# A change to a kernel

A Trainium2 kernel in raw Bass. Each change is traced through the code before it is run; then its result is given, and at the end why.

## The inputs

From the reference program:

~~~python
D_MODEL = 1024
BATCH = 1
SEQ = 256
DEPTH = 2
GRID_W = 64
CTX_LEN = 256
N_MIXERS = 4
Q_BLOCK = 128
ROPE_BASE = 10000.0
EPS = 1e-6
ADA_CHUNKS = 6
RET_HEADS = 4
RET_DK = D_MODEL // RET_HEADS
RET_DV = 2 * RET_DK
RET_CHUNK = 128
DIFF_HEADS = 8
DIFF_DH = D_MODEL // (2 * DIFF_HEADS)
DIFF_DV = 2 * DIFF_DH
NA_HEADS = 16
NA_DH = D_MODEL // NA_HEADS
NA_WIN_H = 8
NA_WIN_W = 16
MLA_HEADS = 16
MLA_Q_RANK = 256
MLA_KV_RANK = 128
MLA_NOPE = 64
MLA_ROPE = 32
MLA_V = 64
MLA_QK = MLA_NOPE + MLA_ROPE
FFN_HIDDEN = -(-8 * D_MODEL // (3 * 256)) * 256
HEAD_DIM = 64
ROT_DIM = HEAD_DIM // 4
ROPE_THETA = 500000.0
A_Q_HEADS = 8
A_KV_HEADS = 2
A_WINDOW = 128
B_GROUPS = ((128, 1), (512, 4), (2048, 16))
N_B_GROUPS = 3
B_HEADS_PER_GROUP = 4
D_FF = 4 * D_MODEL
PLE_DIM = 256
N_BRANCHES = 2
LN_EPS = 1e-5
DEEPNORM_ALPHA = (2 * DEPTH) ** 0.25
DEEPNORM_BETA = (8 * DEPTH) ** -0.25
A_Q_W = A_Q_HEADS * HEAD_DIM
A_KV_W = A_KV_HEADS * HEAD_DIM
B_W = B_HEADS * HEAD_DIM
def setup_inputs(seed=0):
    out = dict(first_inputs(seed))
    for name, value in second_inputs(seed + 1).items():
        if name != "x":
            out[name + "_2"] = value
    return out
def setup_inputs(seed=0):
    import zlib
    import numpy as np
    out = dict(_drawn_inputs(seed))
    spreads = {}
    factors = {'ret_norm_g': 8.0,
     'diff_q_norm_g': 8.0,
     'diff_k_norm_g': 8.0,
     'diff_lambda': 8.0,
     'diff_subln_g': 28.014,
     'b_gate_2': 8.0,
     'a_sink_2': 59.026,
     'w_branch_a_2': 3.319,
     'w_branch_b_2': 4.367,
     'b_ple_gate_2': 5.841}
    for name, (base, spread) in spreads.items():
        noise = np.random.default_rng([zlib.crc32(name.encode()), seed]).standard_normal(out[name].shape)
        drawn = base * np.exp(spread * noise) if base else spread * noise
        out[name] = __import__('jax').numpy.asarray(drawn.astype(out[name].dtype))
    for name, factor in factors.items():
        out[name] = (out[name] * factor).astype(out[name].dtype)
    return out
~~~

## The kernel

This version passes the check below. Parts that the changes do not touch are left out, as marked.

~~~python
import math
from contextlib import ExitStack
import concourse.bass as bass
from concourse import mybir
F32 = mybir.dt.float32
F32R = mybir.dt.float32r
ALU = mybir.AluOpType
ACT = mybir.ActivationFunctionType
AX = mybir.AxisListType
P = 128
D = 1024
KD = D // P
SEQ = 256
EPS = 1e-6
LN_EPS = 1e-5
RH, RDK, RDV = 4, 256, 512
# ... lines 17 to 21 left out
RAW_SLOTS = 4
SPLIT_SLOTS = 4
UNIT = 2048
# ... lines 25 to 28 left out
C_RS = C_SZ + 256
C_SEL = C_RS + 512
# ... lines 31 to 37 left out
C_HELD = C_DC
# ... lines 39 to 41 left out
def layer_steps():
    steps = [("S0", 2), ("S1", 2), ("S2", 2), ("S3", 2), ("G0", 1), ("S4", 2), ("S5", 2)]
    steps += [(f"G{i}", 1) for i in range(1, 8)]
    steps += [("BA0", 1), ("BA1", 1), ("PL", 1), ("BB", 1), ("O", 4), ("PG", 4)]
    steps += [(f"U{i}", 1) for i in range(4)] + [("D0", 2)]
    for g in range(1, 5):
        steps += [(f"U{2 * g + 2}", 1), (f"U{2 * g + 3}", 1), (f"D{g}", 2)]
# ... lines 49 to 70 stand in the diff
    for hf in range(2):
        for n, tiles in (("q", 2), ("k", 4), ("v", 4)):
            steps += [(f"{n}{hf}", t) for t in range(tiles)]
    for j, (name, t) in enumerate(steps):
        last = j + 1 == len(steps) or steps[j + 1][0] != name
        full.append(("unit_used", FIRST_END[name + "b"]) if last else ("f_full", 1 + sum(f[0] == "f_full" for f in full)))
# ... lines 77 to 116 stand in the diff
            if u < U1:
                pair.append(turn[m % 3])
                pair_free.append(FIRST_END["e4" if m < 2 else "e5"] if m < 3 else u - 2)
# ... lines 120 to 123 left out
RAW_OF, RAW_FILL, RAW_BEFORE, PAIR_OF, PAIR_FREE = slots()
class Side:
    def __init__(self):
        self.split = self.loaded = 0
# ... lines 128 to 130 left out
    def next(self, name, n=1):
        self.seen[name] = self.count(name) + n
# ... lines 133 to 140 stand in the diff
    ctx = ExitStack()
    with ctx:
        at_byte = [16512]
        def sb(name, shape, dt=F32, word=None):
            o = at_byte[0] if word is None else word
            n = 4 * math.prod(shape[1:])
            if word is None:
                at_byte[0] += n
                assert at_byte[0] <= 229344
            return nc.alloc_sbuf_tensor_at(name, shape, dt, offset=o, align_bytes=4)
# ... lines 151 to 154 left out
        raw = sb("raw", [P, RAW_SLOTS, UNIT])
# ... lines 156 to 160 left out
        big_at = at_byte[0]
# ... lines 162 to 171 left out
        SPLIT_HI = [w_hi[:, 0, :], w_hi[:, 1, :], w2_hi[:, :], w3_hi[:, :]]
        SPLIT_LO = [w_lo[:, 0, :], w_lo[:, 1, :], w2_lo[:, :], w3_lo[:, :]]
        const = sb("const", [P, C_HELD])
        cols = sb("cols", [P, 161])
        mod = sb("mod", [P, 2, 48, 2])
        ones = sb("ones", [P, P])
        dec = sb("dec", [P, 5, 8])
        lam = sb("lam", [P, 4])
        st = sb("st", [P, 176])
        ps = ctx.enter_context(nc.psum_tensor("ps", [P, 8, 512], F32))
        names = ["unit_used", "hi_ready", "lo_ready", "out_stored", "const_in", "vec_in", "x_in", "dec_in",
# ... lines 183 to 190 stand in the diff
                 "f_read1", "f_sq", "sq_read", "n_var", "n_rt", "n_ready", "k_turned", "k_read", "d_scored",
                 "d_max", "d_exp", "d_mixed", "d_turned", "d_read", "o_full2", "o_read2", "o_sq2", "o_var2",
# ... lines 193 to 197 left out
                 "ln_var", "ln_rstd"]
# ... lines 199 to 208 stand in the diff
            v = arena[:, a:a + n]
            if len(dims) == 2:
                v = v.rearrange("p (a b) -> p a b", a=dims[0])
            if len(dims) == 3:
                v = v.rearrange("p (a b c) -> p a b c", a=dims[0], b=dims[1])
            return v
        def big(t, a, *dims):
# ... lines 216 to 220 left out
                v = v.rearrange("p (a b c) -> p a b c", a=dims[0], b=dims[1])
# ... lines 222 to 228 stand in the diff
        def xm(m, c):
            return at(xm_word(m, c), 256)
# ... lines 231 to 262 left out
        def bank(n, k=1):
            return ps[:, n:n + k, :].rearrange("p b n -> p (b n)")
# ... lines 265 to 267 left out
        def kpn(w):
            return w.rearrange("(k p) n -> p k n", p=P)
# ... lines 270 to 272 left out
        def _(sp):
            s = Side()
            def load(view, n, part):
                u = s.loaded
# ... lines 277 to 286 stand in the diff
            def by_k(w, k0, nk, c0, n):
                b = [0, nk // 2, nk]
                load(lambda d, j: d.rearrange("p (k n) -> p k n", k=nk)[:, b[j]:b[j + 1], :], nk * n,
                     lambda j: kpn(w)[:, k0 + b[j]:k0 + b[j + 1], c0:c0 + n])
            def pair(w, c0, gap):
                load(lambda d, j: d.rearrange("p (k g n) -> p k g n", k=KD, g=2)[:, :, j, :], UNIT,
                     lambda j: kpn(w)[:, :, c0 + j * gap:c0 + j * gap + P])
            def part(w, k0, c0, gap):
# ... lines 295 to 314 stand in the diff
                if h:
                    for k0 in (0, 4):
                        part(w, k0, h * RDK, RH * RDK)
# ... lines 318 to 355 left out
                def strip(c):
                    for k0 in (0, 4):
                        by_k(wi, k0, 4, c * 512, 512)
# ... lines 359 to 398 left out
            for t in range(2):
                sp.wait_ge(sem["x_tile"], 2 + 4 * 2 - 1 + t)
                sp.dma_start(out[0].rearrange("(t p) n -> p t n", p=P)[:, t, :], X2[:, t, :]).then_inc(sem["out_stored"], 16)
            sp.wait_ge(sem["out_stored"], 32)
        @block.gpsimd
        def _(pool):
# ... lines 405 to 432 stand in the diff
            fetch(const[:, C2_D:C2_D + C_MA - C_DC], A["table"][:, C_DC:C_MA], sem["const2_in"])
            fetch(const[:, C2_GAIN:C2_GAIN + 64], bcast(A["diff_q_norm_g"], 64), sem["const2_in"])
            fetch(const[:, C2_GAIN + 64:C2_GAIN + 128], bcast(A["diff_k_norm_g"], 64), sem["const2_in"])
            for i in range(2):
                pool.wait_ge(sem["x_tile"], 4 * i + 2)
                fetch(MA[:, :], A["table"][:, C_MA:C_MA + 512], sem["mask_a"])
                fetch(SINK[:, :], bcast(A["a_sink_2"][i:i + 1, :], 8), sem["sink_in"])
                pool.wait_ge(sem["s_read"], 6 * i + 2)
                fetch(PIN, A["p_2"][i, 0].rearrange("(t p) n -> p t n", p=P), sem["p_in"])
                pool.wait_ge(sem["t_full"], 6 * i + 4)
                fetch(MB[:, :], A["table"][:, C_MB:C_MB + 1024], sem["mask_b"])
                pool.wait_ge(sem["s_full"], 6 * i + 6)
                fetch(LNG[:, :], bcast(A["ln1_g_2"][i:i + 1, :], 1024), sem["ln1_in"])
                fetch(LNB[:, :], bcast(A["ln1_b_2"][i:i + 1, :], 1024), sem["ln1_in"])
                fetch(BPLE[:, :], bcast(A["b_ple_gate_2"][i:i + 1, :], 1024), sem["bple_in"])
                pool.wait_ge(sem["x_tile"], 4 * i + 4)
                fetch(LNG[:, :], bcast(A["ln2_g_2"][i:i + 1, :], 1024), sem["ln2_in"])
                fetch(LNB[:, :], bcast(A["ln2_b_2"][i:i + 1, :], 1024), sem["ln2_in"])
        @block.scalar
        def _(act):
            s = Side()
            def split(n):
# ... lines 455 to 470 stand in the diff
                act.drain()
            def ahead4(name):
                split(FIRST_END[name] + 4)
                act.drain()
            def row(b, a, n):
                if n >= 4:
                    act.wait_ge(sem["ada_used"], 2 * (n - 3))
                act.activation(at(a, 512), bank(b), ACT.Copy).then_inc(sem["row_ready"], 1)
            def modulate(d, shift, scale, m, c0, src):
# ... lines 480 to 485 stand in the diff
            act.wait_ge(sem["dec_abs"], s.next("dec_abs"))
# ... lines 487 to 523 stand in the diff
            def on_hi(h):
                act.wait_ge(sem["ot_mul"], h + 1)
                act.activation(big_hi[:, h * 2048:(h + 1) * 2048], GT.rearrange("p a b -> p (a b)"), ACT.Copy).then_inc(sem["on_hi"], 1)
# ... lines 527 to 548 left out
                    act.wait_ge(sem["on_lo"], h)
# ... lines 550 to 576 left out
                    i.then_inc(sem["sq_ready"], 1)
            def rms(m):
                act.wait_ge(sem["rv_ready"], s.next("rv_ready"))
                act.activation(st[:, 8 + 2 * m:10 + 2 * m], st[:, 4 + 2 * m:6 + 2 * m], ACT.Sqrt).then_inc(sem["rs_ready"], 1)
# ... lines 581 to 585 left out
                act.wait_ge(sem["xt_full"], s.next("xt_full"))
# ... lines 587 to 592 left out
                act.wait_ge(sem["xt_full"], s.next("xt_full"))
# ... lines 594 to 642 left out
            act.wait_ge(sem["xt_full"], s.next("xt_full"))
# ... lines 644 to 672 left out
            def d_exp(h):
                act.wait_ge(sem["d_max"], h + 1)
                a = 4 * (h % 2)
                for m in range(4):
                    i = act.activation(dp(h)[:, m, :], bank(m), ACT.Exp, scale=DDH ** -0.5,
                                       bias=st[:, 104 + a + m:105 + a + m], accum_out=st[:, 112 + a + m:113 + a + m])
# ... lines 679 to 702 left out
            act.wait_ge(sem["xt_full"], s.next("xt_full"))
# ... lines 704 to 787 left out
                    i.then_inc(sem["sq_ready"], 1)
            def tile_rms(t):
                act.wait_ge(sem["rv_ready"], s.next("rv_ready"))
                act.activation(st[:, 8 + t:9 + t], st[:, 4 + t:5 + t], ACT.Sqrt).then_inc(sem["rs_ready"], 1)
            def tile_modulated(t, b):
                act.wait_ge(sem["xt_full"], s.next("xt_full"))
                for c in range(KD):
                    i = act.activation(at(6144 + 1024 * t, 8, P)[:, c, :], bank(b, 2)[:, c * P:(c + 1) * P], ACT.Identity,
                                       bias=mod[:, 1, 24 + c, 0:1], scale=mod[:, 1, 32 + c, 0:1])
                    if c % 4 == 3:
                        i.then_inc(sem["xm_ready"], 1)
# ... lines 799 to 826 left out
            def layer(l):
                base = FIRST_UNITS + l * LAYER_UNITS
                def used(name):
                    act.wait_ge(sem["unit_used"], base + AFTER[name])
                def ahead(name, n=4):
                    split(base + AFTER[name] + n)
                    act.drain()
# ... lines 834 to 860 left out
                def exponentials_b():
                    act.wait_ge(sem["s_max"], s.next("s_max"))
                    pb = PB.rearrange("p g (q n) -> p g q n", q=2)
                    for q in range(2):
                        e = act.activation(pb[:, :, q, :], pb[:, :, q, :], ACT.Exp, scale=0.125,
                                           bias=st[:, 100 + q:101 + q], accum_out=st[:, 104 + q:105 + q])
# ... lines 867 to 1009 left out
        def _(dve):
# ... lines 1011 to 1013 left out
            ts = dve.tensor_scalar
            def flat(v):
                return v.rearrange("p a b -> p (a b)")
            def split(n):
# ... lines 1018 to 1034 stand in the diff
                drain()
            def ahead4(name):
                split(FIRST_END[name] + 4)
                drain()
            stt = dve.scalar_tensor_tensor
            dve.memset(const[:, C_SZ:C_SZ + 256], 0.0).then_inc(sem["sz_set"], 1)
# ... lines 1041 to 1050 left out
            ts(ones_in, ones_in, 1.0, None, ALU.add).then_inc(sem["cols_read"], 1)
# ... lines 1052 to 1073 left out
            ts(dec[:, 2, :], x, 256.0, None, ALU.mult).then_inc(sem["dec_ready"], 1)
# ... lines 1075 to 1077 left out
            drain()
# ... lines 1079 to 1095 stand in the diff
                hi, low = (v[:, c0:c0 + 4, m * 256:(m + 1) * 256] for v in (hT_hi, hT_lo))
                dve.tensor_copy(hi, src)
                drain()
                lo(low, src, hi).then_inc(sem["h_part"], 1)
# ... lines 1100 to 1110 stand in the diff
            def value_norm(h):
# ... lines 1112 to 1122 left out
                dve.reciprocal(st[:, 4:8], st[:, 4:8]).then_inc(sem["var_ready"], 1)
                dve.wait_ge(sem["rstd_ready"], h + 1)
# ... lines 1125 to 1134 left out
            def on_lo(h):
                dve.wait_ge(sem["on_hi"], h + 1)
                lo(big_lo[:, h * 2048:(h + 1) * 2048], flat(GT), big_hi[:, h * 2048:(h + 1) * 2048]).then_inc(sem["on_lo"], 1)
# ... lines 1138 to 1205 left out
                dve.wait_ge(sem["sq_ready"], s.next("sq_ready"))
# ... lines 1207 to 1211 left out
                dve.reciprocal(v, v).then_inc(sem["rv_ready"], 1)
            def normed(m):
                dve.wait_ge(sem["rs_ready"], s.next("rs_ready"))
                for t in (2 * m, 2 * m + 1):
                    i = ts(at(XNB[t], 1024), X4[:, t, :], st[:, 8 + t:9 + t], None, ALU.mult)
                i.then_inc(sem["xn_ready"], 1)
# ... lines 1218 to 1245 left out
            ahead("o2")
# ... lines 1247 to 1253 stand in the diff
            mod_cols(6, *EXTRA[13])
# ... lines 1255 to 1364 left out
            def d_mix(h):
# ... lines 1366 to 1369 left out
                sums = st[:, 112 + a:116 + a].rearrange("p (q m) -> p q m", m=2)
# ... lines 1371 to 1483 left out
                dve.wait_ge(sem["sq_ready"], s.next("sq_ready"))
# ... lines 1485 to 1489 left out
                dve.reciprocal(v, v).then_inc(sem["rv_ready"], 1)
            def tile_normed(t):
                dve.wait_ge(sem["rs_ready"], s.next("rs_ready"))
                ts(at(4096 + 1024 * t, 1024), X2[:, t, :], st[:, 8 + t:9 + t], None, ALU.mult).then_inc(sem["xn_ready"], 1)
            def tile_split(t, c0):
                dve.wait_ge(sem["xm_ready"], s.next("xm_ready"))
# ... lines 1496 to 1499 left out
                lo(low, src, hi).then_inc(sem["h_part"], 1)
# ... lines 1501 to 1566 left out
            def layer(l):
                base = FIRST_UNITS + l * LAYER_UNITS
                def used(name):
                    dve.wait_ge(sem["unit_used"], base + AFTER[name])
                def ahead(name, n=4):
                    split(base + AFTER[name] + n)
                    drain()
# ... lines 1574 to 1638 left out
                def normalise_b():
                    p4 = PB.rearrange("p g (q n) -> p g q n", q=2)
                    drain()
                    dve.wait_ge(sem["s_exp"], s.next("s_exp"))
                    dve.reciprocal(st[:, 108:110], st[:, 104:106])
                    drain()
                    for q in range(2):
                        j = ts(p4[:, :, q, :], p4[:, :, q, :], st[:, 108 + q:109 + q], None, ALU.mult)
                    j.then_inc(sem["s_ready"], 1)
# ... lines 1648 to 1676 left out
                    dve.wait_ge(sem["unit_used"], base)
# ... lines 1678 to 1730 left out
                pv_lo_a(1)
# ... lines 1732 to 1739 stand in the diff
                normalise_b()
# ... lines 1741 to 1743 left out
                copied(6)
# ... lines 1745 to 1753 stand in the diff
                ahead("BA0")
# ... lines 1755 to 1759 left out
                branch_a(2, 20)
# ... lines 1761 to 1773 stand in the diff
                    else:
# ... lines 1775 to 1778 left out
                    op(gs(2 * i), gs(2 * i), gs(8 + 2 * i), ALU.add).then_inc(sem["mix_ready"], 1)
                def mix_lo(i):
                    dve.wait_ge(sem["mix_hi"], s.next("mix_hi"))
                    c = slice(i * 512, (i + 1) * 512)
                    stt(out=big_lo[:, c], in0=gs(2 * i), scalar=0.5, in1=big_hi[:, c].bitcast(F32), op0=ALU.mult, op1=ALU.subtract).then_inc(sem["mix_lo"], 1)
                branch_b(0)
                for i in range(1, 4):
# ... lines 1786 to 1791 stand in the diff
                split(base + AFTER["O"] + 2)
                x_lo(0, 6)
                split(base + AFTER["O"] + 3)
# ... lines 1795 to 1798 left out
                def gate_in(t):
                    op(PGT[:, t, :], bank(2 + 2 * t, 2), BPLE, ALU.add).then_inc(sem["gl_ready"], 1)
# ... lines 1801 to 1834 left out
                    dve.wait_ge(sem["unit_used"], base + LAYER_UNITS)
# ... lines 1836 to 1839 left out
        def _(pe):
# ... lines 1841 to 1845 left out
            def used(i):
                i.then_inc(sem["unit_used"], 1)
            def hT(k):
# ... lines 1849 to 1853 left out
            def turn(out, src):
# ... lines 1855 to 1880 stand in the diff
            def strip(b, name, x, k0, nk, ks, first, last, tiles=range(4)):
                w = unit(name, nk)
                for k in ks:
                    for t in tiles:
                        xs = [v[:, t * P:(t + 1) * P] for v in x(k0 + k)]
                        i = product(bank(b + t), xs, [v[:, k, :] for v in w], first and k == 0, last and k == nk - 1)
                return i
# ... lines 1888 to 1891 left out
            pe.wait_ge(sem["ident_in"], 16)
            pe.wait_ge(sem["vec_in"], 96)
            turn(bank(7)[:, 0:P], vec[:, :])
            turn(bank(7)[:, P:P + 33], vec2[0:33, :]).then_inc(sem["cols_full"], 1)
            pe.wait_ge(sem["silu_c"], 1)
            def x_turned(t):
                pe.wait_ge(sem["xn_ready"], s.next("xn_ready"))
                if t >= 2:
                    pe.wait_ge(sem["xt_read"], t - 1)
# ... lines 1901 to 1925 stand in the diff
                pe.wait_ge(sem["sc_read"], h + 1)
# ... lines 1927 to 1997 left out
                pe.wait_ge(sem["xn_ready"], s.next("xn_ready"))
# ... lines 1999 to 2001 left out
                i.then_inc(sem["xt_full"], 1)
# ... lines 2003 to 2029 left out
            pe.wait_ge(sem["on_lo"], RH)
# ... lines 2031 to 2055 left out
                pe.wait_ge(sem["h_part"], 6)
# ... lines 2057 to 2061 left out
                pe.wait_ge(sem["h_part"], 8)
# ... lines 2063 to 2129 left out
            def f_tile(n):
                name, t = F_STEPS[n]
                pe.wait_ge(f_read[n % 2], n // 2)
                last = n + 1 == len(F_STEPS) or F_STEPS[n + 1][0] != name
# ... lines 2134 to 2141 left out
            pe.wait_ge(sem["h_part"], 9)
            f_part(0, "q0a", 0, 0)
            used(f_part(1, "q0a", 0, 1))
            pe.wait_ge(sem["h_part"], 10)
# ... lines 2146 to 2157 left out
            pe.wait_ge(sem["h_part"], 12)
# ... lines 2159 to 2278 left out
                pe.wait_ge(sem["xn_ready"], s.next("xn_ready"))
                for c in range(KD):
                    i = turn(bank(b, 2)[:, c * P:(c + 1) * P], at(4096 + 1024 * t, 1024)[:, c * P:(c + 1) * P])
                i.then_inc(sem["xt_full"], 1)
# ... lines 2283 to 2292 left out
                            pe.wait_ge(sem["h_part"], 15 if k == 0 else 16)
# ... lines 2294 to 2342 left out
            def layer(l):
                base = FIRST_UNITS + l * LAYER_UNITS
# ... lines 2345 to 2351 stand in the diff
                        xs = [v[:, t * P:(t + 1) * P] for v in x(k0 + k)]
                        i = product(dst, xs, [v[:, k, :] for v in w], start and k == 0, stop and k == nk - 1)
                    return i
                def chunk(dst, w, j, x, nk):
                    for k in range(nk):
                        i = product(dst, [v[:, k, j * P:(j + 1) * P] for v in w], x(k), k == 0, k == nk - 1)
                    return i
# ... lines 2359 to 2363 left out
                def strip(name, t, b, signal=None):
                    for j in range(2):
                        w = unit(name, j, 4)
                        i = tile_rows(bank(b), t, w, h2, 4 * j, 4, j == 0, j == 1)
                        if t == 1:
                            used(i)
                    if t == 0:
                        i.then_inc(sem["in_half"], 1)
# ... lines 2372 to 2616 left out
def table():
# ... lines 2618 to 2628 left out
    for a, quarter, c0, s0, width in ((0, 64, C_RC, C_RS, 256), (0, 16, C_DC, C_DS, 64)):
        for tb in range(2):
            pos = tb * P + p
            parts = [rotation(q, 10000.0, quarter, 1) for q in (pos // 64, pos % 64)]
# ... lines 2633 to 2661 left out
    A = {n: nc.dram_tensor(n, a.shape, mybir.dt.from_np(a.dtype), kind="ExternalInput").ap() for n, a in arrays.items()}
# ... lines 2663 to 2665 left out
~~~

## The check

Each version is built for the chip and then run in the instruction-level simulator with its race detector on. The run must end, and the outputs must be finite and agree with the reference within bounds. A version can fail by a data race, a semaphore race, a deadlock, NaN or inf, wrong values, a read of memory that it has not written, or a refusal by the build. The simulator fills memory that was never written with NaN and refuses most reads of bytes that still belong to an earlier tile.

## Change 1, to the kernel above

~~~diff
--- before.py
+++ after.py
@@ -49,22 +49,21 @@
     steps += [(f"U{i}", 1) for i in range(12, 16)] + [("D5", 2), ("DQ", 4)]
     return steps
 def first_units():
-    out = [("A0", 2, UNIT, True), ("A2", 2, UNIT, True), ("qa0", 1, UNIT, False)]
-    out += [("A1", 2, UNIT, True), ("A3", 2, UNIT, True), ("qb0", 1, UNIT, False)]
+    out = []
     for h in range(RH):
-        out += [(f"{n}{h}", 1, UNIT, False) for n in (("qa", "qb") if h else ()) + ("g0", "g1", "va", "vb")]
-    out += [(f"o{j}", 1, UNIT, False) for j in range(8)]
-    out += [(f"u{c}", 1, UNIT, False) for c in range(14)]
-    out += [("d0", 1, UNIT, False), ("d1", 1, UNIT, False), ("d2", 1, 1536, False), ("u14", 1, UNIT, False)]
-    out += [("d3", 1, UNIT, False), ("d4", 1, UNIT, False), ("d5", 1, 1536, False)]
-    out += [(f"u{c}", 1, UNIT, False) for c in range(15, 22)]
-    out += [(f"e{j}", 1, 1536 if j in (2, 5) else UNIT, False) for j in range(6)]
-    out += [(f"{n}{hf}{k}", 1, UNIT, False) for hf in range(2) for n in "qkv" for k in "ab"]
-    out += [(f"r{j}", 1, UNIT, False) for j in range(4)]
+        out += [(f"{n}{h}", UNIT) for n in ("qa", "qb", "g0", "g1", "va", "vb")]
+    out += [(f"o{j}", UNIT) for j in range(8)]
+    out += [(f"u{c}", UNIT) for c in range(14)]
+    out += [("d0", UNIT), ("d1", UNIT), ("d2", 1536), ("u14", UNIT)]
+    out += [("d3", UNIT), ("d4", UNIT), ("d5", 1536)]
+    out += [(f"u{c}", UNIT) for c in range(15, 22)]
+    out += [(f"e{j}", 1536 if j in (2, 5) else UNIT) for j in range(6)]
+    out += [(f"{n}{hf}{k}", UNIT) for hf in range(2) for n in "qkv" for k in "ab"]
+    out += [(f"r{j}", UNIT) for j in range(4)]
     for first, last, w in ((0, 8, 0), (8, 12, 2), (12, 16, 4), (16, 22, 6)):
-        out += [(f"f{c}", 1, UNIT, False) for c in range(first, last)]
-        out += [(f"w{w}", 1, UNIT, False), (f"w{w + 1}", 1, UNIT, False)]
-    out += [(f"w{j}", 1, 1024 if j % 2 else UNIT, False) for j in range(8, 12)]
+        out += [(f"f{c}", UNIT) for c in range(first, last)]
+        out += [(f"w{w}", UNIT), (f"w{w + 1}", UNIT)]
+    out += [(f"w{j}", 1024 if j % 2 else UNIT) for j in range(8, 12)]
     return out
 def projections():
     steps, full, norm = [], [], []
@@ -77,40 +76,29 @@
         norm.append(None if name[0] == "v" else sum(k is not None for k in norm))
     return steps, full, norm
 NAMED = first_units()
-FIRST_END = {name: sum(n for _, n, _, _ in NAMED[:i + 1]) for i, (name, _, _, _) in enumerate(NAMED)}
-FIRST_AT = {name: FIRST_END[name] - n for name, n, _, _ in NAMED}
-NAMED_UNITS = sum(n for _, n, _, _ in NAMED)
+FIRST_AT = {name: i for i, (name, _) in enumerate(NAMED)}
+FIRST_END = {name: i + 1 for i, (name, _) in enumerate(NAMED)}
+FRONT = (0, 2, 1, 3)
 EXTRA = [(0, n) for n in range(4, 12)] + [(1, n) for n in range(12)]
 F_STEPS, F_FULL, F_NORM = projections()
-FIRST_UNITS = NAMED_UNITS
+FIRST_UNITS = len(NAMED)
 LAYER_STEPS = layer_steps()
 LAYER_UNITS = sum(n for _, n in LAYER_STEPS)
 AFTER = {name: sum(n for _, n in LAYER_STEPS[:i + 1]) for i, (name, _) in enumerate(LAYER_STEPS)}
 TOTAL_UNITS = FIRST_UNITS + 2 * LAYER_UNITS
 D0, U1 = FIRST_AT["q0a"], FIRST_AT["r0"]
-def unsplit():
-    out = [False] * TOTAL_UNITS
-    for name, n, _, whole in NAMED:
-        for u in range(FIRST_AT[name], FIRST_END[name]):
-            out[u] = whole
-    return out
-WHOLE = unsplit()
-SPLIT_UNITS = [u for u in range(TOTAL_UNITS) if not WHOLE[u]]
-SPLIT_NO = [sum(not w for w in WHOLE[:u]) for u in range(TOTAL_UNITS)]
-ORDER = [name for name, _, _, whole in NAMED if not whole]
 def slots():
     raw, fill, before, pair, pair_free, seen, held = [], [], [], [], [], {}, {}
     for u in range(TOTAL_UNITS):
-        r = u % 4 if u < 8 else 1 + (u - 8) % 3
+        r = 1 + u % 3
         raw.append(r)
         seen[r] = seen.get(r, 0) + 1
         fill.append(seen[r])
         before.append(held.get(r))
         held[r] = u
-        n = SPLIT_NO[u]
         if u < D0:
-            pair.append(n % 2)
-            pair_free.append(SPLIT_UNITS[n - 2] + 1 if n >= 2 else 0)
+            pair.append(u % 2)
+            pair_free.append(max(0, u - 1))
         else:
             turn = (pair[FIRST_AT["e4"]], 3, pair[FIRST_AT["e5"]], 2)
             m, j = u - D0, u - U1
@@ -133,8 +121,8 @@
         return self.seen[name]
 def sizes():
     out = [UNIT] * TOTAL_UNITS
-    for name, _, m, _ in NAMED:
-        out[FIRST_END[name] - 1] = m
+    for name, m in NAMED:
+        out[FIRST_AT[name]] = m
     return out
 SIZES = sizes()
 def build(nc, A, out):
@@ -183,8 +171,8 @@
                  "lam_in", "const2_in", "mask_a", "mask_b", "sink_in", "p_in", "ln1_in", "ln2_in", "bple_in",
                  "ones_set", "silu_c", "dec_abs", "dec_exp", "dec_ready", "lam_arg", "lam_exp", "x_ready",
                  "sq_ready", "rv_ready", "rs_ready", "xn_ready", "roped", "mask_arg", "mask_exp", "var_ready",
-                 "rstd_ready", "on_hi", "on_lo", "ident_in", "sel_in", "sz_set", "cols_full", "cols_read",
-                 "xt_full", "xt_read", "xm_ready", "h_part", "ada_in", "ada_used", "row_ready", "at_full",
+                 "rstd_ready", "on_hi", "on_lo", "ident_in", "sz_set", "cols_full", "cols_read",
+                 "xt_full", "xt_read", "xm_ready", "h_part", "front_used", "xc_in", "ada_used", "row_ready", "at_full",
                  "mod_ready", "qk_read", "g_read", "qkt_full", "qkt_read", "sc_full", "sc_read", "v_read",
                  "rpv_full", "on_ready", "ot_full", "ot_mul", "rg_full", "rg_read", "xa_read", "x0_ready",
                  "tile_full", "gm_ready", "diag_ready", "silu_ready", "hid_hi", "hid_lo", "f_full", "f_read0",
@@ -199,10 +187,11 @@
         sem = {n: ctx.enter_context(nc.semaphore(n)) for n in names}
         f_read = [sem["f_read0"], sem["f_read1"]]
         p_read = [sem["p_read0"], sem["p_read1"]]
-        unit_in = [ctx.enter_context(nc.semaphore(f"unit_in{r}")) for r in range(RAW_SLOTS)]
+        unit_in = {r: ctx.enter_context(nc.semaphore(f"unit_in{r}")) for r in range(1, RAW_SLOTS)}
+        front_in = [ctx.enter_context(nc.semaphore(f"front_in{j}")) for j in range(8)]
+        ada_in = [ctx.enter_context(nc.semaphore(f"ada_in{j}")) for j in range(3)]
         ident = const[:, C_IDENT:C_IDENT + P]
         dist = const[:, C_DIST:C_DIST + 384]
-        select = const[:, C_SEL:C_SEL + 2]
         def at(a, *dims):
             n = math.prod(dims)
             assert a + n <= ARENA
@@ -222,7 +211,11 @@
             return v
         X4, XN4 = at(0, 4, 1024), at(4096, 4, 1024)
         vec, vec2, lvec = at(8192, 128), at(8320, 128), at(8448, 256)
-        XT, XNB = at(0, 8, 512), (4096, 6144, 5120, 7168)
+        XTL, XTC, XNB = at(9984, 8, 256), at(0, 8, 256), (4096, 6144, 5120, 7168)
+        FRONT_IN = [sb(f"front{j}", [P, 4, 512], F32, big_at + 4 * UNIT * j)[:, :, :] for j in range(8)]
+        EXTRA_IN = [FRONT_IN[3], FRONT_IN[7], raw[:, 0, :].rearrange("p (k n) -> p k n", k=4)]
+        def extra_at(e):
+            return (e % 3, e // 3 + 1) if e < 24 else (2, e - 15)
         SZ = const[:, C_SZ:C_SZ + 256].rearrange("p (k m) -> p k m", k=KD)
         def xm_word(m, c):
             return (4096 if c < 4 else 6144) + m * 1024 + (c % 4) * 256
@@ -277,10 +270,8 @@
                 assert n == SIZES[u], (u, n, SIZES[u])
                 r = RAW_OF[u]
                 v = RAW_BEFORE[u]
-                if v is not None and WHOLE[v]:
-                    sp.wait_ge(sem["unit_used"], v + 1)
-                elif v is not None:
-                    sp.wait_ge(sem["lo_ready"], SPLIT_NO[v] + 1)
+                if v is not None:
+                    sp.wait_ge(sem["lo_ready"], v + 1)
                 for j in range(2):
                     sp.dma_start(view(raw[:, r, 0:n], j), part(j)).then_inc(unit_in[r], 16)
                 s.loaded += 1
@@ -295,20 +286,16 @@
                 load(lambda d, j: d.rearrange("p (k g n) -> p k g n", k=4, g=2)[:, :, j, :], UNIT,
                      lambda j: kpn(w)[:, k0:k0 + 4, c0 + j * gap:c0 + j * gap + 256])
             sp.dma_start(const[:, 0:P], A["table"][:, 0:P]).then_inc(sem["ident_in"], 16)
-            sp.dma_start(vec[96:104], A["c"][0].rearrange("(j n) -> j n", n=P)).then_inc(sem["vec_in"], 16)
-            sp.dma_start(vec[104:112], A["c_ctx"].rearrange("(j n) -> j n", n=P)).then_inc(sem["vec_in"], 16)
-            sp.dma_start(vec[0:96], A["ada_b"].rearrange("a (j n) -> (a j) n", n=P)).then_inc(sem["vec_in"], 16)
-            sp.dma_start(vec[112:128], A["ret_norm_g"][0].rearrange("(j n) -> j n", n=P)).then_inc(sem["vec_in"], 16)
-            sp.dma_start(vec2[0:32], A["b_gate_2"].rearrange("a (j n) -> (a j) n", n=P)).then_inc(sem["vec_in"], 16)
-            sp.dma_start(vec2[32:33], A["diff_subln_g"]).then_inc(sem["vec_in"], 16)
-            def modulation(n):
+            def modulation(j):
                 for k0 in (0, 4):
-                    by_k(A["ada_w"][0], k0, 4, n * 512, 512)
+                    f = 2 * j + k0 // 4
+                    for k in (0, 2):
+                        sp.dma_start(FRONT_IN[f][:, k:k + 2, :], kpn(A["ada_w"][0])[:, k0 + k:k0 + k + 2, FRONT[j] * 512:(FRONT[j] + 1) * 512]).then_inc(front_in[f], 16)
             w = A["ret_w_in"][0]
             modulation(0)
+            modulation(1)
+            part(w, 0, 0, RH * RDK)
             modulation(2)
-            part(w, 0, 0, RH * RDK)
-            modulation(1)
             modulation(3)
             part(w, 4, 0, RH * RDK)
             for h in range(RH):
@@ -405,28 +392,28 @@
             s = Side()
             def fetch(dst, src, name):
                 pool.dma_start(dst, src).then_inc(name, 16)
+            fetch(X4[:, 0:2, :], A["x"][0].rearrange("(t p) n -> p t n", p=P), sem["x_in"])
+            fetch(X4[:, 2:4, :], A["ctx"][0].rearrange("(t p) n -> p t n", p=P), sem["xc_in"])
             pool.memset(ones[:], 1.0).then_inc(sem["ones_set"], 1)
             fetch(dec[:, 0, :], bcast(A["ret_decay_logit"].rearrange("a b c -> a (b c)"), 8), sem["dec_in"])
             fetch(lvec[:, :], bcast(A["diff_lambda"].rearrange("a b c -> a (b c)"), 256), sem["lam_in"])
-            fetch(const[:, C_SEL:C_SEL + 2], A["table"][:, C_SEL:C_SEL + 2], sem["sel_in"])
-            def load_x():
-                fetch(X4[:, 0:2, :], A["x"][0].rearrange("(t p) n -> p t n", p=P), sem["x_in"])
-                fetch(X4[:, 2:4, :], A["ctx"][0].rearrange("(t p) n -> p t n", p=P), sem["x_in"])
-            load_x()
             fetch(const[:, C_DIST:C_SZ], A["table"][:, C_DIST:C_SZ], sem["const_in"])
             fetch(const[:, C_RS:C_SEL], A["table"][:, C_RS:C_SEL], sem["const_in"])
             def modulation(e):
                 d, n = EXTRA[e // 2]
                 k0 = 4 * (e % 2)
-                if e:
-                    pool.wait_ge(sem["ada_used"], e)
-                else:
-                    pool.wait_ge(sem["unit_used"], FIRST_END["qa0"])
-                fetch(raw[:, 0, :].rearrange("p (k n) -> p k n", k=4), kpn(A["ada_w"][d])[:, k0:k0 + 4, n * 512:(n + 1) * 512], sem["ada_in"])
+                if e == 0:
+                    pool.wait_ge(sem["front_used"], 4)
+                if e == 2:
+                    pool.wait_ge(sem["xm_ready"], 4)
+                if e >= 3:
+                    pool.wait_ge(sem["ada_used"], e - 2 if e < 24 else e)
+                fetch(EXTRA_IN[extra_at(e)[0]], kpn(A["ada_w"][d])[:, k0:k0 + 4, n * 512:(n + 1) * 512], ada_in[extra_at(e)[0]])
             for e in range(25):
                 modulation(e)
             pool.wait_ge(sem["ot_full"], RH)
-            load_x()
+            fetch(X4[:, 0:2, :], A["x"][0].rearrange("(t p) n -> p t n", p=P), sem["x_in"])
+            fetch(X4[:, 2:4, :], A["ctx"][0].rearrange("(t p) n -> p t n", p=P), sem["xc_in"])
             for e in range(25, 2 * len(EXTRA)):
                 modulation(e)
             pool.wait_ge(sem["ada_used"], 2 * len(EXTRA))
@@ -455,16 +442,15 @@
                 while s.split < min(n, TOTAL_UNITS):
                     u = s.split
                     m = SIZES[u]
-                    if not WHOLE[u]:
-                        act.wait_ge(unit_in[RAW_OF[u]], 32 * RAW_FILL[u])
-                        if PAIR_FREE[u] > 0:
-                            act.wait_ge(sem["unit_used"], PAIR_FREE[u])
-                        act.activation(SPLIT_HI[PAIR_OF[u]][:, 0:m], raw[:, RAW_OF[u], 0:m], ACT.Copy).then_inc(sem["hi_ready"], 1)
+                    act.wait_ge(unit_in[RAW_OF[u]], 32 * RAW_FILL[u])
+                    if PAIR_FREE[u] > 0:
+                        act.wait_ge(sem["unit_used"], PAIR_FREE[u])
+                    act.activation(SPLIT_HI[PAIR_OF[u]][:, 0:m], raw[:, RAW_OF[u], 0:m], ACT.Copy).then_inc(sem["hi_ready"], 1)
                     s.split += 1
             def used(name):
                 act.wait_ge(sem["unit_used"], FIRST_END[name])
             def ahead(name):
-                split(SPLIT_UNITS[ORDER.index(name) + 2] + 1)
+                split(FIRST_END[name] + 2)
                 act.drain()
             def split_to(name):
                 split(FIRST_END[name])
@@ -480,6 +466,12 @@
                 for c in range(c0, c0 + 4):
                     i = act.activation(xm(m, c), src(c), ACT.Identity, bias=mod[:, d, shift * 8 + c, m:m + 1], scale=mod[:, d, scale * 8 + c, m:m + 1])
                 i.then_inc(sem["xm_ready"], 1)
+            act.dma_start(vec[96:104], A["c"][0].rearrange("(j n) -> j n", n=P)).then_inc(sem["vec_in"], 16)
+            act.dma_start(vec[104:112], A["c_ctx"].rearrange("(j n) -> j n", n=P)).then_inc(sem["vec_in"], 16)
+            act.dma_start(vec[0:96], A["ada_b"].rearrange("a (j n) -> (a j) n", n=P)).then_inc(sem["vec_in"], 16)
+            act.dma_start(vec[112:128], A["ret_norm_g"][0].rearrange("(j n) -> j n", n=P)).then_inc(sem["vec_in"], 16)
+            act.dma_start(vec2[0:32], A["b_gate_2"].rearrange("a (j n) -> (a j) n", n=P)).then_inc(sem["vec_in"], 16)
+            act.dma_start(vec2[32:33], A["diff_subln_g"]).then_inc(sem["vec_in"], 16)
             act.wait_ge(sem["cols_full"], 1)
             act.wait_ge(sem["sz_set"], 1)
             act.activation(SZ[:, :, 0:2].rearrange("p k m -> p m k"), bank(7)[:, V_C:V_C + 16].rearrange("p (m k) -> p m k", m=2), ACT.Silu).then_inc(sem["silu_c"], 1)
@@ -487,37 +479,41 @@
             act.activation(dec[:, 2, :], dec[:, 1, :], ACT.Exp, scale=-1.0).then_inc(sem["dec_exp"], 1)
             act.wait_ge(sem["lam_arg"], s.next("lam_arg"))
             act.activation(lam[:, 2:4], lam[:, 0:2], ACT.Exp).then_inc(sem["lam_exp"], 1)
-            act.wait_ge(sem["x_in"], 32)
-            for t in range(4):
-                i = act.activation(at(XNB[t], 1024), X4[:, t, :], ACT.Square, accum_out=st[:, t:t + 1])
-            i.then_inc(sem["sq_ready"], 1)
-            act.wait_ge(sem["rv_ready"], s.next("rv_ready"))
-            act.activation(st[:, 8:12], st[:, 4:8], ACT.Sqrt).then_inc(sem["rs_ready"], 1)
+            for m in range(2):
+                act.wait_ge(sem["xc_in" if m else "x_in"], 16)
+                for t in (2 * m, 2 * m + 1):
+                    i = act.activation(at(XNB[t], 1024), X4[:, t, :], ACT.Square, accum_out=st[:, t:t + 1])
+                i.then_inc(sem["sq_ready"], 1)
+                act.wait_ge(sem["rv_ready"], s.next("rv_ready"))
+                act.activation(st[:, 8 + 2 * m:10 + 2 * m], st[:, 4 + 2 * m:6 + 2 * m], ACT.Sqrt).then_inc(sem["rs_ready"], 1)
             def turned_x(t):
                 act.wait_ge(sem["xt_full"], s.next("xt_full"))
-                act.activation(XT[:, :, t * P:(t + 1) * P], bank(4 + 2 * (t % 2), 2).rearrange("p (c n) -> p c n", c=KD), ACT.Copy).then_inc(sem["xt_read"], 1)
-            used("A0")
+                act.activation((XTC if t >= 2 else XTL)[:, :, (t % 2) * P:(t % 2 + 1) * P], bank(4 + 2 * (t % 2), 2).rearrange("p (c n) -> p c n", c=KD), ACT.Copy).then_inc(sem["xt_read"], 1)
+            def front(n):
+                act.wait_ge(sem["front_used"], n)
+            front(1)
             row(0, 8960, 0)
-            act.wait_ge(sem["xn_ready"], 4)
             turned_x(0)
+            front(2)
+            row(1, 9472, 1)
             turned_x(1)
-            used("A2")
-            row(1, 9472, 1)
+            act.drain()
+            act.wait_ge(sem["mod_ready"], 2)
+            modulate(0, 0, 1, 0, 0, lambda c: XTL[:, c, :])
+            split(FIRST_END["qa0"])
+            act.wait_ge(sem["xn_ready"], 2)
             turned_x(2)
             turned_x(3)
             act.drain()
-            act.wait_ge(sem["mod_ready"], 2)
-            for m in range(2):
-                modulate(0, 0, 1, m, 0, lambda c: XT[:, c, m * 256:(m + 1) * 256])
-            split(FIRST_END["qa0"])
-            used("A1")
+            modulate(0, 0, 1, 1, 0, lambda c: XTC[:, c, :])
+            split(FIRST_END["qb0"])
+            front(3)
             row(0, 8960, 2)
-            used("A3")
+            front(4)
             row(1, 9472, 3)
-            split(FIRST_END["qb0"])
             act.wait_ge(sem["mod_ready"], 4)
-            for m in range(2):
-                modulate(0, 0, 1, m, 4, lambda c: XT[:, c, m * 256:(m + 1) * 256])
+            modulate(0, 0, 1, 0, 4, lambda c: XTL[:, c, :])
+            modulate(0, 0, 1, 1, 4, lambda c: XTC[:, c, :])
             def normed(h):
                 act.wait_ge(sem["var_ready"], s.next("var_ready"))
                 act.activation(st[:, 8:12], st[:, 4:8], ACT.Sqrt).then_inc(sem["rstd_ready"], 1)
@@ -1018,17 +1014,16 @@
                 while s.split < min(n, TOTAL_UNITS):
                     u = s.split
                     m = SIZES[u]
-                    if not WHOLE[u]:
-                        dve.wait_ge(sem["hi_ready"], SPLIT_NO[u] + 1)
-                        op(SPLIT_LO[PAIR_OF[u]][:, 0:m], raw[:, RAW_OF[u], 0:m],
-                           SPLIT_HI[PAIR_OF[u]][:, 0:m].bitcast(F32), ALU.subtract).then_inc(sem["lo_ready"], 1)
+                    dve.wait_ge(sem["hi_ready"], u + 1)
+                    op(SPLIT_LO[PAIR_OF[u]][:, 0:m], raw[:, RAW_OF[u], 0:m],
+                       SPLIT_HI[PAIR_OF[u]][:, 0:m].bitcast(F32), ALU.subtract).then_inc(sem["lo_ready"], 1)
                     s.split += 1
             def lo(dst, src, hi):
                 return op(dst, src, hi.bitcast(F32), ALU.subtract)
             def used(name):
                 dve.wait_ge(sem["unit_used"], FIRST_END[name])
             def ahead(name):
-                split(SPLIT_UNITS[ORDER.index(name) + 2] + 1)
+                split(FIRST_END[name] + 2)
                 drain()
             def split_to(name):
                 split(FIRST_END[name])
@@ -1079,17 +1074,23 @@
             dve.tensor_reduce(lam[:, 0:2], lprod[:, :, :], AX.X, ALU.add).then_inc(sem["lam_arg"], 1)
             dve.wait_ge(sem["lam_exp"], s.next("lam_exp"))
             dve.scalar_tensor_tensor(out=lam[:, 0:1], in0=lam[:, 3:4], scalar=-LAMBDA_INIT, in1=lam[:, 2:3], op0=ALU.add, op1=ALU.subtract)
-            dve.wait_ge(sem["sq_ready"], s.next("sq_ready"))
-            ts(st[:, 4:8], st[:, 0:4], 1.0 / D, EPS, ALU.mult, ALU.add)
-            drain()
-            dve.reciprocal(st[:, 4:8], st[:, 4:8]).then_inc(sem["rv_ready"], 1)
-            dve.wait_ge(sem["rs_ready"], s.next("rs_ready"))
-            for t in range(4):
-                ts(at(XNB[t], 1024), X4[:, t, :], st[:, 8 + t:9 + t], None, ALU.mult).then_inc(sem["xn_ready"], 1)
+            for m in range(2):
+                dve.wait_ge(sem["sq_ready"], s.next("sq_ready"))
+                v = st[:, 4 + 2 * m:6 + 2 * m]
+                ts(v, st[:, 2 * m:2 * m + 2], 1.0 / D, EPS, ALU.mult, ALU.add)
+                drain()
+                dve.reciprocal(v, v).then_inc(sem["rv_ready"], 1)
+                dve.wait_ge(sem["rs_ready"], s.next("rs_ready"))
+                for t in (2 * m, 2 * m + 1):
+                    ts(at(XNB[t], 1024), X4[:, t, :], st[:, 8 + t:9 + t], None, ALU.mult).then_inc(sem["xn_ready"], 1)
             def mod_cols(b, d, n):
                 dve.wait_ge(sem["at_full"], s.next("at_full"))
                 bias = cols[:, d * 48 + 4 * n:d * 48 + 4 * n + 4].unsqueeze(2).to_broadcast([P, 4, 2])
-                op(mod[:, d, 4 * n:4 * n + 4, :], bank(b)[:, 0:8].rearrange("p (j m) -> p j m", m=2), bias, ALU.add).then_inc(sem["mod_ready"], 1)
+                parts = bank(b).rearrange("p (j q m) -> p j m q", j=4, q=4)[:, :, 0:2, :]
+                m = mod[:, d, 4 * n:4 * n + 4, :]
+                dve.tensor_reduce(m, parts, AX.X, ALU.add)
+                drain()
+                op(m, m, bias, ALU.add).then_inc(sem["mod_ready"], 1)
             def rows_split(m, c0):
                 dve.wait_ge(sem["xm_ready"], s.next("xm_ready"))
                 src = at(xm_word(m, c0), 4, 256)
@@ -1100,11 +1101,11 @@
             mod_cols(2, 0, 0)
             mod_cols(3, 0, 2)
             rows_split(0, 0)
+            split(FIRST_END["qa0"])
             rows_split(1, 0)
-            split(FIRST_END["qa0"])
+            split(FIRST_END["qb0"])
             mod_cols(2, 0, 1)
             mod_cols(3, 0, 3)
-            split(FIRST_END["qb0"])
             rows_split(0, 4)
             rows_split(1, 4)
             drain()
@@ -1247,7 +1248,8 @@
             mod_cols(1, *EXTRA[12])
             used("o3")
             dve.wait_ge(sem["rg_read"], 1)
-            dve.wait_ge(sem["x_in"], 64)
+            dve.wait_ge(sem["x_in"], 32)
+            dve.wait_ge(sem["xc_in"], 32)
             add_strip(4, 0, True)
             ahead("o3")
             ahead("o4")
@@ -1732,8 +1734,8 @@
                 ahead("G3")
                 dve.wait_ge(sem["mask_b"], 16 * (l + 1))
                 maxima_b()
+                normalise_b()
                 ahead("G4")
-                normalise_b()
                 ahead("G5")
                 pt_lo(5, 3)
                 maxima_b()
@@ -1745,9 +1747,9 @@
                 branch_a(0, 17)
                 pt_lo(5, 3)
                 maxima_b()
-                ahead("G7")
                 normalise_b()
                 pv_lo_b(1)
+                ahead("G7")
                 used("BA0")
                 copied(11)
                 branch_a(1, 19)
@@ -1761,13 +1763,12 @@
                 used("BA1")
                 copied(13)
                 branch_a(3, 21)
-                ahead("BA1")
                 dve.wait_ge(sem["ple_hi"], s.next("ple_hi"))
                 lo(big_lo[:, PIN0:PIN0 + 512], bank(4), big_hi[:, PIN0:PIN0 + 512]).then_inc(sem["t_read"], 1)
                 pv_lo_b(2)
+                ahead("BA1")
                 pt_lo(5, 3)
                 pv_lo_b(3)
-                ahead("PL")
                 def branch_b(i):
                     if i < 3:
                         dve.wait_ge(sem["bb_full"], s.next("bb_full"))
@@ -1786,6 +1787,7 @@
                     branch_b(i)
                     mix_lo(i - 1)
                 mix_lo(3)
+                ahead("PL")
                 ahead("BB")
                 dve.wait_ge(sem["o_full"], s.next("o_full"))
                 ln1(0, 2)
@@ -1855,26 +1857,27 @@
                 return pe.transpose(out, src, ident[0:src.shape[0], 0:src.shape[0]])
             def unit(name, nk):
                 u = FIRST_END[name] - 1
-                pe.wait_ge(sem["lo_ready"], SPLIT_NO[u] + 1)
+                pe.wait_ge(sem["lo_ready"], u + 1)
                 return [w[PAIR_OF[u]][:, 0:SIZES[u]].rearrange("p (k n) -> p k n", k=nk) for w in (SPLIT_HI, SPLIT_LO)]
             def sums(b, w, k0):
                 for k in range(4):
                     i = pe.matmul(ps[32 * k:32 * k + 32, b, :], SZ[:, k0 + k, :], w[:, k, :], start=(k0 == 0), stop=(k0 == 4))
                 return i
-            def chunk(name, b):
-                for j in range(2):
-                    u = FIRST_AT[name] + j
-                    pe.wait_ge(unit_in[RAW_OF[u]], 32 * RAW_FILL[u])
-                    used(sums(b, raw[:, RAW_OF[u], :].rearrange("p (k n) -> p k n", k=4), 4 * j))
+            def chunk(j, b):
+                for h in range(2):
+                    pe.wait_ge(front_in[2 * j + h], 32)
+                    i = sums(b, FRONT_IN[2 * j + h], 4 * h)
+                i.then_inc(sem["front_used"], 1)
             def extra(b):
                 e = s.next("extra") - 1
-                pe.wait_ge(sem["ada_in"], 16 * (e + 1))
-                sums(b, raw[:, 0, :].rearrange("p (k n) -> p k n", k=4), 4 * (e % 2)).then_inc(sem["ada_used"], 1)
+                r, n = extra_at(e)
+                pe.wait_ge(ada_in[r], 16 * n)
+                sums(b, EXTRA_IN[r], 4 * (e % 2)).then_inc(sem["ada_used"], 1)
             def to_cols(b, a):
                 n = s.next("row_ready")
                 pe.wait_ge(sem["row_ready"], n)
                 for j in range(4):
-                    i = pe.matmul(bank(b)[:, 2 * j:2 * j + 2], at(a, 512)[:, j * P:(j + 1) * P], select, start=True, stop=True)
+                    i = turn(bank(b)[:, j * P:(j + 1) * P], at(a, 512)[:, j * P:(j + 1) * P])
                 i.then_inc(sem["at_full"], 1)
             def mod_read():
                 pe.wait_ge(sem["mod_ready"], s.count("row_ready"))
@@ -1901,25 +1904,31 @@
                 for c in range(KD):
                     i = turn(bank(4 + 2 * (t % 2), 2)[:, c * P:(c + 1) * P], at(XNB[t], 1024)[:, c * P:(c + 1) * P])
                 i.then_inc(sem["xt_full"], 1)
-            chunk("A0", 0)
+            chunk(0, 0)
             pe.wait_ge(sem["cols_read"], 1)
             x_turned(0)
+            to_cols(2, 8960)
+            chunk(1, 1)
             x_turned(1)
-            pe.wait_ge(sem["sel_in"], 16)
-            to_cols(2, 8960)
-            chunk("A2", 1)
+            to_cols(3, 9472)
             x_turned(2)
             x_turned(3)
-            to_cols(3, 9472)
-            pe.wait_ge(sem["h_part"], 2)
-            strip(4, "qa0", hT, 0, 4, range(4), True, False).then_inc(sem["unit_used"], 1)
-            chunk("A1", 0)
-            chunk("A3", 1)
+            pe.wait_ge(sem["h_part"], 1)
+            pe.wait_ge(sem["xt_read"], 4)
+            strip(4, "qa0", hT, 0, 4, range(4), True, False, (0, 1))
+            chunk(2, 0)
             pe.wait_ge(sem["mod_ready"], 2)
             to_cols(2, 8960)
+            pe.wait_ge(sem["h_part"], 2)
+            strip(4, "qa0", hT, 0, 4, (0, 1), True, False, (2, 3))
+            chunk(3, 1)
+            strip(4, "qa0", hT, 0, 4, (2,), True, False, (2, 3))
             to_cols(3, 9472)
+            used(strip(4, "qa0", hT, 0, 4, (3,), True, False, (2, 3)))
+            pe.wait_ge(sem["h_part"], 3)
+            strip(4, "qb0", hT, 4, 4, range(4), False, True, (0, 1))
             pe.wait_ge(sem["h_part"], 4)
-            used(strip(4, "qb0", hT, 4, 4, range(4), False, True))
+            used(strip(4, "qb0", hT, 4, 4, range(4), False, True, (2, 3)))
             def values(h):
                 a = head_banks(h)[0]
                 pe.wait_ge(sem["v_read"], h + 1)
@@ -2345,7 +2354,7 @@
                 start_of = {name: base + AFTER[name] - n for name, n in LAYER_STEPS}
                 def unit(name, j, nk):
                     u = start_of[name] + j
-                    pe.wait_ge(sem["lo_ready"], SPLIT_NO[u] + 1)
+                    pe.wait_ge(sem["lo_ready"], u + 1)
                     return [w[PAIR_OF[u]].rearrange("p (k n) -> p k n", k=nk) for w in (SPLIT_HI, SPLIT_LO)]
                 def tile_rows(dst, t, w, x, k0, nk, start, stop):
                     for k in range(nk):
~~~

### Trace

1. Hunks in order.
 - `first_units`, `FIRST_AT/END`, `slots`, `sizes`: eight front units leave the stream; raw slot `1 + u % 3`; pairs `u % 2`.
 - Names and semaphores: `front_used`, `xc_in`, `front_in[8]`, `ada_in[3]` added; `sel_in`, `ada_in`, `unit_in0`, `select` gone.
 - Views: `XTL`, `XTC`, `FRONT_IN` over the big area, `EXTRA_IN`, `extra_at`.
 - SP: `load` wait, vec DMAs removed, `modulation(j)` into `FRONT_IN`.
 - Pool: x and ctx fetched first on two semaphores; new extra waits.
 - ACT: split, vec DMAs, per-half RMS, new front order.
 - DVE: split, per-half RMS, `mod_cols` reduces, split order, `xc_in`, layer reorder.
 - PE: `unit`, `chunk`, `extra`, `to_cols` by transposes, front order.

2. Unit numbers. qa0 is u=0, qb0 u=1, g00 u=2. Slots run 1,2,3,1. Unit 3 reloads slot 1 after `lo_ready >= 1`, which is the low split of unit 0; that split itself waits for the high split. Pair 0 is reused by u=2 after `unit_used >= 1`, qa0's increment. A middle unit u=50 waits for 49 used units, so unit 48 is finished. Only `used` calls on stream units raise `unit_used` now; `chunk` raises `front_used`. The counts fit.

3. Does the modulation sum survive the loss of `select`? `sums` writes bank rows `32 * k` with a 32-column `SZ`; columns 0 and 1 carry silu, the rest zero. A transpose of each 128-column block puts row 32q+m into column j*128+32q+m. `rearrange("p (j q m) -> p j m q", j=4, q=4)[:, :, 0:2, :]` keeps m=0,1, and the X reduce sums four q into [P,4,2]. A `drain()` separates it from the in-place bias add. Source is PSUM only, legal for VectorE. FRONT = 0,2,1,3 agrees with `mod_cols` 0,2,1,3. Values are the same.

4. `to_cols` now fills 512 columns of a bank. In the front the banks are 2 and 3; the second pair comes after `mod_ready >= 2`, which follows both DVE reads. Bank 7's column data was read before `cols_read`, and `silu_c` covers ACT. The later extras' banks stand in lines left out; the printed lines show no other live data there.

5. Front sums. Bank 0 is rewritten by `chunk(2, 0)` after PE waited for `row_ready` 1 in `to_cols`; bank 1 by `chunk(3, 1)` after `row_ready` 2. Word 8960 is rewritten by row 2 after `front_used` 3, issued after the first transposes; the Trainium skill's tensor page says matmuls complete in program order. Each `front_in` takes two 16s and is awaited at 32.

6. Arena overlays. X4 covers words 0..4095, XTC 0..2047, that is x tiles 0 and 1. Could `turned_x(2)` overwrite an X4 tile still being normalised? ACT waits `xn_ready >= 2`, after both DVE reads, and its own squares precede `sq_ready` and the answer `rv_ready`. Closed. XTL covers 9984..12031, above the rows ending at 9984. `xm` for m=0,c0=0 writes 4096..5119, the normed tile 0, after `xt_full` 1; m=1 writes 5120..6143, tile 2, after `turned_x(2)`; c0=4 writes 6144 and 7168, tiles 1 and 3, also transposed. `act.drain()` precedes both first modulates.

7. RMS by halves. ACT raises `sq_ready` twice and DVE waits with `next` twice; `rv_ready`, `rs_ready` likewise. Columns 4:6 and 6:8 are separate. `xn_ready` still totals four. `x_in` reaches 16, then 32 after `ot_full`; `xc_in` the same; DVE waits 32 on both before the addition. The second increments cannot meet the first waits.

8. Deadlock in the front? PE: chunk 0, x0, to_cols (row 0), chunk 1, x1, to_cols (row 1), x2, x3. ACT: row 0, turned 0, row 1, turned 1, modulate after `mod_ready` 2, split qa0, turned 2 and 3. PE's x2 needs `xt_read` 1 and x3 needs 2, both already raised. Strip tiles 0,1 need `h_part` 1, unit 0 and `xt_read` 4. ACT then gives modulate m=1, split qb0, row 2 after chunk 2. PE to_cols needs row 2; `h_part` 2 comes from DVE after split qa0. Row 3 follows chunk 3. DVE's last `mod_cols` frees ACT's `mod_ready >= 4`. No cycle.

9. Strips. Tiles 0,1 write banks 4,5 from the latent half; tiles 2,3 write banks 6,7 with k=0,1, then 2, then 3. `first and k == 0` starts each bank once; qb0 ends it at k=3. Banks 4..7 were freed by `xt_read` 4. One `used` per unit.

10. Extras. e=0,1 write FRONT_IN[3] and [7] after `front_used` 4. e=2 writes raw slot 0, which no unit uses, after `xm_ready` 4. e=3 reuses slot 0 of EXTRA_IN after `ada_used` 1, e=23 after 21, e=24 slot 2 after 24. Counts: e=23 gives (2,8), e=24 (2,9), e=39 (2,24). Consistent.

11. FRONT_IN against the big area. The eight buffers take 64 KiB from `big_at`. `on_hi(h)` and `on_lo(h)` write 2048 words each, four heads, so 32 KiB high and 32 KiB low. If these lie first in the area, blocks 3 and 7 are exactly head 3's, written last. The layout and PE's head order are left out. Not decided by a printed fault.

12. ACT's vec DMAs: six, `vec_in` 96 on PE. Same bytes, HWDGE queue; matched.

13. DVE layer reorder. `ahead("PL")` now follows `mix_lo(3)`. Does BB starve? `ahead("BA0")` already splits through BA0+4 = O's first unit. ACT's split of O's fourth unit needs a raw slot freed by O's first: done. `ahead("BA1")` moved past `pv_lo_b(2)`: ACT's O second unit needs PL's low split, supplied by G6's call. `normalise_b` before `ahead("G4")` needs `s_exp`; if ACT splits to G4+4 first, its slot depends on G5, split by G1's call. `normalise_b` has its own drains, and BA1's drain still precedes `branch_b`. No cycle.

14. Forecast: no printed line yields a fault. The riskiest access is Pool's extras into FRONT_IN and raw slot 0, closed by `front_used` 4, `xm_ready` 4 and `ada_used`; the remaining doubt is the unprinted layout and the wider `to_cols` banks. A pass is expected.

Verdict before the run: it passes the check (chance of passing: 77 in 100).

### Result

The version passed the check. It also gave the right result on a Trainium2 chip.

## Why change 1 passed

A near version failed with a data race:

~~~text
RaceCondition: Single-core race (core 0)
WRITE(raw_50) without proper synchronization with prior op WRITE(raw_50) that updates ada_in2 to 128, but this WRITE only waited on ada_in2 >= 112. Both are SDMA packets (numbered per (queue, engine) ring, over the whole run, in the order their producers registered them): prior is packets on SWDGE queue 0 (qPoolDynamic) engines 0,1,2,3,4,5,6,7,8,9,10,11,12,13,14,15 (#29 on engine 0); current is packets on SWDGE queue 0 (qPoolDynamic) engines 0,1,2,3,4,5,6,7,8,9,10,11,12,13,14,15 (#30 on engine 0): same ring (engine 0), but no packet from #29 up to (not including) #30 carries DMB or WB, and a b [cut]
[cut]
~~~

From that version to this one:

~~~diff
--- before.py
+++ after.py
@@ -408,5 +408,5 @@
                     pool.wait_ge(sem["xm_ready"], 4)
                 if e >= 3:
-                    pool.wait_ge(sem["ada_used"], e - 2 if e <= 24 else e)
+                    pool.wait_ge(sem["ada_used"], e - 2 if e < 24 else e)
                 fetch(EXTRA_IN[extra_at(e)[0]], kpn(A["ada_w"][d])[:, k0:k0 + 4, n * 512:(n + 1) * 512], ada_in[extra_at(e)[0]])
             for e in range(25):
~~~

The place most easily broken is the change of rotation at extra 24. Below 24, `extra_at` rotates three buffers, so extra e reuses the buffer of e-3 and `ada_used >= e - 2` is enough. From 24 on, every extra goes to buffer 2, `raw[:, 0, :]`. Extra 23 is `(2, 8)` and extra 24 is `(2, 9)`: the same buffer, back to back.

The conditional `e - 2 if e < 24 else e` makes extra 24 wait for 24, so PE has consumed extra 23. PE's `extra` waits for `ada_in[r]` at `16 * n` before its matmuls, so extra 23's data has also landed.

The near version's `e <= 24` makes that wait 22. That covers extras 0 to 21, of which extra 20, `(2, 7)`, is the last in buffer 2: 7 × 16 = 112, the message's `ada_in2 >= 112`. The prior write is the one that takes `ada_in2` to 128 = 8 × 16, extra 23. The counts fix the pair as extras 23 and 24.

The deciding rule, from the message and the Trainium skill's DMA page, is that sharing a ring does not order two DMA writes; a wait on the completion count does. The chip result of the near version is not run.

The trace in hindsight. The forecast was right. Step 10 decided it: it placed `e=23` at (2,8), `e=24` at (2,9), and gave the wait of 24, which is the line that the near version loses.

Step 8 is false at "both already raised": `to_cols(3, 9472)` waits only for `row_ready` 2, which ACT increments before `turned_x(1)`, so only `xt_read` 1 is then sure. `xt_read` 2 is still owed, but `turned_x(1)` needs nothing later from PE, so no cycle follows.

Steps 4 and 11 rested on left-out lines for the later `to_cols` banks and the big area's layout. The pass settles both doubts for the simulated run; the correct chip result shows no harm in that run.

To carry over. When a buffer rotation changes its period part way, work out the buffer and the required consumed count for the last extra of the old rule and the first of the new. Two DMA writes to the same bytes of a buffer are not ordered by sharing a queue; a completion wait between them orders them.
